# A change to a kernel

A Trainium2 kernel in raw Bass. Each change is traced through the code before it is run; then its result is given, and at the end why.

## The inputs

From the reference program:

~~~python
D_MODEL = 1024
BATCH = 1
SEQ = 256
DEPTH = 2
CHUNK = 64
Q_BLOCK = 128
NORM_EPS = 1e-6
N_MIXERS = 2
N_GDN_LAYERS = (DEPTH + 1) // 2
N_MLA_LAYERS = DEPTH // 2
GDN_K_HEADS = D_MODEL // 128
GDN_V_HEADS = 2 * GDN_K_HEADS
GDN_HEAD_K = 128
GDN_HEAD_V = 128
GDN_CONV = 4
GDN_KEY_DIM = GDN_K_HEADS * GDN_HEAD_K
GDN_VAL_DIM = GDN_V_HEADS * GDN_HEAD_V
GDN_CONV_DIM = 2 * GDN_KEY_DIM + GDN_VAL_DIM
GDN_IN_DIM = GDN_CONV_DIM + GDN_VAL_DIM + 2 * GDN_V_HEADS
MLA_HEADS = D_MODEL // 128
MLA_Q_RANK = 3 * D_MODEL // 8
MLA_KV_RANK = D_MODEL // 4
MLA_NOPE = 128
MLA_ROPE = 64
MLA_V = 128
MLA_IN_DIM = MLA_Q_RANK + MLA_KV_RANK + MLA_ROPE
ROPE_BASE = 10000.0
D_FF = -(-8 * D_MODEL // (3 * 256)) * 256
HEAD_DIM = 64
ROPE_THETA = 10000.0
BLOCK = 128
NEG_INF = -1e30
DA_HEADS = D_MODEL // (2 * HEAD_DIM)
DA_QK = DA_HEADS * 2 * HEAD_DIM
DA_V = DA_HEADS * 2 * HEAD_DIM
WINDOW = 128
SW_HEADS = D_MODEL // HEAD_DIM
SW_KV_HEADS = 4
SW_GROUP = SW_HEADS // SW_KV_HEADS
def setup_inputs(seed=0):
    out = dict(first_inputs(seed))
    for name, value in second_inputs(seed + 1).items():
        if name != "x":
            out[name + "_2"] = value
    return out
def setup_inputs(seed=0):
    import zlib
    import numpy as np
    out = dict(_drawn_inputs(seed))
    spreads = {}
    factors = {'gdn_out_norm': 2.866,
     'mla_q_norm': 8.0,
     'mla_kv_norm': 6.503,
     'ffn_norm_2': 3.323,
     'da_q_norm_2': 5.159,
     'da_k_norm_2': 5.117,
     'da_subln_2': 3.762,
     'kv_norm_2': 8.0,
     'k_norm_2': 8.0,
     'sw_q_norm_2': 8.0,
     'sw_sinks_2': 24.132}
    for name, (base, spread) in spreads.items():
        noise = np.random.default_rng([zlib.crc32(name.encode()), seed]).standard_normal(out[name].shape)
        drawn = base * np.exp(spread * noise) if base else spread * noise
        out[name] = __import__('jax').numpy.asarray(drawn.astype(out[name].dtype))
    for name, factor in factors.items():
        out[name] = (out[name] * factor).astype(out[name].dtype)
    return out
~~~

## The kernel

This version passes the check below. Parts that the changes do not touch are left out, as marked.

~~~python
from contextlib import ExitStack
import math
import concourse.bass as bass
from concourse import mybir
F32 = mybir.dt.float32
F32R = mybir.dt.float32r
I32 = mybir.dt.int32
BF16 = mybir.dt.bfloat16
ALU = mybir.AluOpType
ACT = mybir.ActivationFunctionType
AX_X = mybir.AxisListType.X
P = 128
SEQ = 256
T = SEQ // P
# ... lines 15 to 21 left out
KH, VH, GD = 8, 16, 128
QKV = (2 * KH + VH) * GD
VAL = VH * GD
QKV_TILES = QKV // P
TAPS = 4
GH = 4
GROUPS = VH // GH
GA = GH // 2
GROUP_TILES = 2 * GA + GH
LEVELS = 7
STEPS = (LEVELS - 1) // 2
# ... lines 33 to 52 left out
for _name, _cols in [("gdn_a_log", VH), ("gdn_dt_bias", VH), ("da_lambda_2", 4 * HD), ("da_q_norm_2", 2 * HD), ("da_k_norm_2", 2 * HD),
# ... lines 54 to 60 left out
for _name, _cols in [("ident", P), ("cum", P), ("ones", P), ("incl", P), ("level", LEVELS * P),
# ... lines 62 to 65 left out
class Signals:
    def __init__(self, sem):
        self.x_loaded = [sem(f"x_loaded{t}") for t in range(T)]
        self.gates_loaded = sem("gates_loaded")
        self.angles_loaded = sem("angles_loaded")
        self.levels_loaded = sem("levels_loaded")
        self.late_loaded = sem("late_loaded")
        self.rows_loaded = sem("rows_loaded")
        self.stored = sem("stored")
        self.seeded = sem("seeded")
        self.table_psum = sem("table_psum")
        self.table_ready = sem("table_ready")
        self.angles = sem("angles")
        self.rope_ready = sem("rope_ready")
        self.act_step = sem("act_step")
        self.dve_step = sem("dve_step")
        self.pool_step = sem("pool_step")
        self.w_hi = sem("w_hi")
        self.w_lo = sem("w_lo")
        self.piece_used = sem("piece_used")
        self.hi = sem("hi")
        self.ffn_hi = sem("ffn_hi")
        self.ffn_prod = sem("ffn_prod")
        self.ffn_mm = sem("ffn_mm")
        self.ffn_tp = sem("ffn_tp")
        self.xT_psum = sem("xT_psum")
        self.xg_ready = sem("xg_ready")
        self.h_hi = sem("h_hi")
        self.h_lo = sem("h_lo")
        self.ssq_done = sem("ssq_done")
        self.rs_done = sem("rs_done")
        self.y_ready = sem("y_ready")
        self.out_ready = sem("out_ready")
        self.ba_psum = sem("ba_psum")
        self.qup_psum = sem("qup_psum")
        self.kvup_psum = sem("kvup_psum")
        self.lat_hi = sem("lat_hi")
        self.x_ready = sem("x_ready")
        self.sq_done = sem("sq_done")
        self.inv_done = sem("inv_done")
        self.rstd_done = sem("rstd_done")
        self.hn_v = sem("hn_v")
        self.sums = sem("sums")
        self.half_sum = sem("half_sum")
        self.tp_psum = sem("tp_psum")
        self.tp_v = sem("tp_v")
        self.tp_a = sem("tp_a")
        self.ffn_sg = sem("ffn_sg")
        self.ffn_act = sem("ffn_act")
        self.conv_done = sem("conv_done")
        self.silu_done = sem("silu_done")
# ... lines 117 to 124 stand in the diff
        self.gl_ready = sem("gl_ready")
        self.gcum_psum = sem("gcum_psum")
        self.gcum_ready = sem("gcum_ready")
        self.eg_ready = sem("eg_ready")
        self.kq_psum = sem("kq_psum")
        self.kq_sq = sem("kq_sq")
        self.beta_ready = sem("beta_ready")
        self.scales_ready = sem("scales_ready")
        self.gb_psum = sem("gb_psum")
        self.diff_ready = sem("diff_ready")
        self.dexp_ready = sem("dexp_ready")
        self.d_ready = sem("d_ready")
        self.kk_psum = sem("kk_psum")
        self.qk_psum = sem("qk_psum")
        self.at_ready = sem("at_ready")
        self.qk_ready = sem("qk_ready")
        self.y0_ready = sem("y0_ready")
        self.gx_psum = sem("gx_psum")
        self.gx_ready = sem("gx_ready")
        self.steps_summed = sem("steps_summed")
        self.p_psum = sem("p_psum")
        self.p_ready = sem("p_ready")
        self.q_psum = sem("q_psum")
        self.less_ready = sem("less_ready")
        self.w_psum = sem("w_psum")
        self.w_ready = sem("w_ready")
        self.r_psum = sem("r_psum")
        self.gy_ready = sem("gy_ready")
        self.v_psum = sem("v_psum")
        self.vt_ready = sem("vt_ready")
        self.u_psum = sem("u_psum")
        self.vd_ready = sem("vd_ready")
        self.s_psum = sem("s_psum")
        self.s_ready = sem("s_ready")
        self.ks_psum = sem("ks_psum")
        self.qs_psum = sem("qs_psum")
        self.qs_read = sem("qs_read")
        self.r_ready = sem("r_ready")
        self.vn1_ready = sem("vn1_ready")
        self.o_psum = sem("o_psum")
        self.g_end = sem("g_end")
        self.og_sq = sem("og_sq")
        self.og_ready = sem("og_ready")
        self.og_psum = sem("og_psum")
        self.og_hi = sem("og_hi")
        self.og_lo = sem("og_lo")
        self.kr_copied = sem("kr_copied")
        self.kr_ready = sem("kr_ready")
        self.lss_done = sem("lss_done")
# ... lines 174 to 208 left out
    def __init__(self, sem, name, rounds, scale, masks, dv, by=None):
# ... lines 210 to 219 left out
        self.eng, self.sem, self.n, self.turn = eng, sem, 0, 0
# ... lines 221 to 224 left out
    def wait(self):
        self.eng.wait_ge(self.sem, self.turn + self.n)
    def begin(self, i, per):
        self.start, self.per = self.n, per
# ... lines 229 to 233 left out
def program(nc, a, out):
    with ExitStack() as ctx:
        def sb(name, cols, dt=F32, rows=P):
            return ctx.enter_context(nc.sbuf_tensor(name, [rows, cols], dt))
        def sem(name):
            return ctx.enter_context(nc.semaphore(name))
        s = Signals(sem)
        psum = ctx.enter_context(nc.psum_tensor("psum", [P, 8 * HALF], F32))
        B = [psum[:, i * HALF:(i + 1) * HALF] for i in range(8)]
# ... lines 243 to 274 left out
        def const(name):
            at, cols = CONST[name]
            return consts[:, at:at + cols]
        ident, ones = const("ident"), const("ones")
        LEVEL_AT, MASKS_AT = CONST["level"][0], CONST["mask_mla"][0]
# ... lines 280 to 316 left out
        a_ba = add([piece(a["gdn_w_in"], 0, KC, QKV + VAL, 2 * VH)])
# ... lines 318 to 327 left out
        a_gout = add_projection(a["gdn_w_out"], VH)
# ... lines 329 to 374 left out
            return g_x[:, t, 0:GH // 2, :].rearrange("p q (e n) -> p (q e) n", e=2)
        g_p = take(T, GH, P)
        cv = take(4, SEQ)
        ba_rows = cell(SEQ)
        ba = cell(T * 2 * VH).rearrange("p (t n) -> p t n", t=T)
        beta = cell(T * VH).rearrange("p (t n) -> p t n", t=T)
        gl = cell(T * VH).rearrange("p (t n) -> p t n", t=T)
        gcum = cell(T * VH).rearrange("p (t n) -> p t n", t=T)
        ed0 = cell(VH)
        neg_eg1, eg1 = cell(VH), cell(VH)
        tmp32 = [cell(T * VH).rearrange("p (t n) -> p t n", t=T) for _ in range(3)]
        kq_ssq = [cell(2 * T * GA) for _ in range(2)]
        kq_root = [cell(2 * T * GA) for _ in range(2)]
        k_len, k_inv, q_inv = ([cell(T * GA) for _ in range(2)] for _ in range(3))
        beta_k = [cell(T * GH) for _ in range(2)]
        oss, oss_root = ([cell(T * GH) for _ in range(2)] for _ in range(2))
        l_cat = view(arena, 0, T, LAT)
        l_kr2 = view(arena, 1408, T, 2, ROPE)
        l_krT = view(arena, 1664, SEQ)
        l_qr = view(arena, 1920, T, LH, ROPE)
        l_qnT = view(arena, 2944, LH, SEQ)
        l_knT = view(arena, 4992, LH, SEQ)
        l_v = view(arena, 7040, T, LH, 129)
        l_cqT = view(parts, 9104, 2, QR // P, SEQ)
        l_ckvT = view(parts, 10640, 2, KVR // P, SEQ)
        l_squares = view(work, 2048, T, QR + KVR)
        l_qrT = view(work, 7936, LH // 2, SEQ)
        lss, lat_rs = cell(2 * T), cell(2 * T)
        at_o = view(work, 0, T, D)
        at_oT = view(parts, 0, 2, 8, SEQ)
        at_s = view(work, 5632, 2, 2, 3 * P)
        at_pT = view(work, 7168, 2, 3 * P)
        at_maps = view(work, 4096, T, 2, P)
        nmax, esum, erecs = ([cell(4).rearrange("p (t j) -> p t j", t=T) for _ in range(2)] for _ in range(3))
        esink = [cell(4).rearrange("p (t j) -> p t j", t=T) for _ in range(4)]
        scratch = view(work, 6400, 4096)
        qk_sq = view(work, 6400, 2, T, HALF)
        rot = view(work, 8448, 4, T, HALF // 2)
        d_qk = view(arena, 0, T, 2048)
        d_v = view(arena, 4096, T, DA_HEADS, 129)
        d_qT = view(arena, 6160, 8, SEQ)
        d_kT = view(arena, 8208, 8, SEQ)
        w_k = view(arena, 4096, T, SW_KV, HD)
        w_v = view(arena, 4608, T, SW_KV, HD + 1)
        w_k2 = view(arena, 5128, T, SW_KV, 2, HD)
        w_qT = view(arena, 6152, 8, SEQ)
        w_q = view(arena, 8200, T, D)
        w_kT = view(arena, 10248, SW_KV, SEQ)
        sw_squares = view(work, 2048, 3, T, HALF)
        q_by = cell(T * 16).rearrange("p (t n) -> p t n", t=T)
# ... lines 425 to 430 stand in the diff
        posf = cell(4)
        rotary = view(work, 11264, 3, 2 * T, 32)
        ang, turn_, m1 = rotary[:, 0, :, :], rotary[:, 1, :, :], rotary[:, 2, :, :]
        def masks_of(at, heads):
            return const("level")[:, at * P:(at + 1) * P].unsqueeze(1).to_broadcast([P, heads, P])
        def per_head(vec, n=GD):
            return vec.unsqueeze(2).to_broadcast([P, vec.shape[1], n])
        def by_head(flat):
            return flat.rearrange("p (h n) -> p h n", h=GH)
        def both(v):
            return v.rearrange("p t h n -> p (t h) n")
        def g_step(g, step, t):
            return (g * STEPS + step) * T + t + 1
        def later_blocks(v, step, first):
            n = 2 << (2 * step)
            if len(v.shape) == 2:
                return v.rearrange("p (b m) -> p b m", m=4 * n)[:, :, first * n:4 * n]
            return v.rearrange("p h (b m) -> p h b m", m=4 * n)[:, :, :, first * n:4 * n]
        def packed(flat, step, first):
            n = 2 << (2 * step)
            cols = P * (4 - first) // 4
            return flat[:, 0:GH * cols].rearrange("p (h b m) -> p h b m", h=GH, m=(4 - first) * n)
        def tile_bank(i):
            return B[(6, 7, 5)[i % 3] if i < 7 else 6 + i % 2][:, 0:SEQ]
        def kv_latents():
            return [(l_ckvT[:, :, n, :], 4, n * SEQ, gain("mla_kv_norm", n)) for n in range(KVR // P)]
        def q_latents():
            return [(l_cqT[:, :, n, :], 4 + n // 2, (n % 2) * SEQ, gain("mla_q_norm", n)) for n in range(QR // P)]
        NORM_GAINS = {0: ("norm_mix", 0), 1: ("norm_ffn", 0), 2: ("norm_mix", 8), 3: ("norm_ffn", 8),
                      5: ("attn_norm_2", 0), 6: ("ffn_norm_2", 0), 7: ("attn_norm_2", 8), 8: ("ffn_norm_2", 8)}
        TURN = {k: n for n, k in enumerate(sorted(NORM_GAINS)[1:])}
        GAINED = {k: n for n, k in enumerate(k for k in TURN if k != 7)}
        WEIGHT_GAINS = {n0 + r: [GAIN_AT[name] + row + 2 * (r % 4) + q for q in range(2)]
                        for n0, count, name, row in ((a_kv, 4, "kv_norm_2", 0), (a_swq, 8, "attn_norm_2", 8)) for r in range(count)}
        MAGIC = 1597463007.0
        ROUND = 1.5 * 2.0 ** 23
        TWO_PI = (6.28125, 0.00193500518798828125, 3.0199159819567e-07)
        PI_IN = 3.1415925
        def piece_slot(slots, n):
            k, cols, _ = pieces[n]
            return slots[n % len(slots)][:, 0:k * cols]
        def gain_row(k, h):
            name, row = NORM_GAINS[k]
            at = GAIN_AT[name] + row + 4 * h
            return gains[:, at:at + 4].unsqueeze(2).to_broadcast([P, 4, P])
        def turned_tiles(dst, b, t, h):
            return dst[:, b, 4 * h:4 * h + 4, t * P:(t + 1) * P]
        def quads(flat):
            return flat.rearrange("p (k n) -> p k n", k=4)
        def pairs(flat):
# ... lines 481 to 487 left out
        def split_high(act, n):
# ... lines 489 to 493 left out
            if n in WEIGHT_GAINS:
                for q, row in enumerate(WEIGHT_GAINS[n]):
                    half = slice(q * HALF, (q + 1) * HALF)
# ... lines 497 to 501 left out
        def split_low(dve, n):
# ... lines 503 to 505 left out
            if n in WEIGHT_GAINS:
                for q, row in enumerate(WEIGHT_GAINS[n]):
                    half = slice(q * HALF, (q + 1) * HALF)
# ... lines 509 to 530 left out
        def fill_bank(pe, call, n):
# ... lines 532 to 534 left out
            for src, col in call.fills[n][0]:
                rows, cols = src.shape[0], src.shape[1]
                last = nc.tensor.transpose(bank[0:cols, col:col + rows], src, ident[0:rows, 0:rows])
# ... lines 538 to 575 left out
        def pair_fills(source, dst, tiles, by=None):
# ... lines 577 to 610 left out
        def keys_of(t):
            return slice(t * P, t * P + (t + 1) * P)
# ... lines 613 to 621 left out
        def rotate_gained(own, tt, src, dst, tables, steps=(0, 1, 2), read=None):
# ... lines 623 to 625 left out
            for step in steps[:]:
                if step < 2:
                    for q in (2 * step, 2 * step + 1):
                        own(tt(m[q], (x1, x2, x2, x1)[q], tables[q].unsqueeze(2).to_broadcast([P, src.shape[1], n, 32]), ALU.mult))
# ... lines 630 to 640 left out
        def rotate_maps(own, tt, at, side):
            x1, x2 = (at.rearrange("p t (h m two n) -> p t h m two n", m=2, two=2, n=32)[:, :, :, :, e, :] for e in range(2))
            m = [rot[:, q, :, :].rearrange("p t (h m n) -> p t h m n", m=2, n=32) for q in range(4)]
            for q, xx in enumerate((x1, x2, x2, x1)):
                for t in range(T):
                    table = da_tables[:, side, q, t, :, :].unsqueeze(1).to_broadcast([P, 4, 2, 32])
# ... lines 647 to 659 left out
        def rotate_chunk(own, tt, src, dst, pairs=halves_of, table=1):
            n = src.shape[2]
            c, si = (rope[:, table, f, :, :].unsqueeze(2).to_broadcast([P, T, n, 32]) for f in range(2))
# ... lines 663 to 690 left out
        def _(pe):
            mm = nc.tensor.matmul
            def first_norm():
                for t in range(T):
                    pe.wait_ge(s.hn_v, t + 1)
                    for n, (ins, _) in enumerate(tp_norm0.fills):
                        for src, col in ins[t::T]:
                            last = nc.tensor.transpose(B[n][:, col:col + P], src, ident)
                        if t:
                            last.then_inc(s.tp_psum, 1)
            def turn_x(k, t):
                pe.wait_ge(s.x_ready, 2 * TURN[k] + t + 1)
                for h in range(2):
                    for q in range(4):
                        f = 4 * h + q
                        last = nc.tensor.transpose(B[4 + 2 * t + h][:, q * P:(q + 1) * P], x[:, t, f * P:(f + 1) * P], ident)
# ... lines 707 to 709 left out
            def mm3(out, lhs, rhs, start, stop):
                mm(out, lhs[0], rhs[0], start=start, stop=False)
                mm(out, lhs[0], rhs[1], start=False, stop=False)
                return mm(out, lhs[1], rhs[0], start=False, stop=stop)
# ... lines 714 to 769 left out
                    if n == 0 and second:
                        second()
                    part(n, 1).then_inc(s.piece_used, 1)
                for t in range(T):
                    if k is None and t:
                        last_halves(pr, src)
                        continue
                    for n in range(pr.pieces - TAIL, pr.pieces):
                        if ready and t == 0:
                            ready(n)
                        last = part(n, t)
                        if t:
                            last.then_inc(s.piece_used, 1)
                            if k and n == pr.pieces - TAIL:
                                turn_x(k, 0)
                    if t == 0:
                        last.then_inc(s.sums, 1)
            def tile(i):
                n = tile_piece[i]
                w = [slot[:, :].rearrange("p (k n) -> p k n", k=KC) for slot in (w_high[n % SPLIT], w_low[n % SPLIT])]
                if i >= 3:
                    pe.wait_ge(s.conv_done, i - 2 if i < 8 else i - 1)
                if i % GROUP_TILES < 2 and i >= 2 * GROUP_TILES:
                    pe.wait_ge(s.z_silu, 2 * (i // GROUP_TILES - 2) + i % 2 + 1)
                pe.wait_ge(s.w_lo, n + 1)
                for k in range(KC):
                    last = mm3(tile_bank(i), [w[b][:, k, :] for b in range(2)],
                               [hT[:, b, k, :] for b in range(2)], k == 0, k == KC - 1)
                last.then_inc(s.piece_used, 1)
            def z_quarter(g, r):
                w = landed(pe, z_piece[g] + r)
                for t in range(T):
                    if r == 0:
                        if g + 1 < GROUPS:
                            pe.wait_ge(s.conv_done, GROUP_TILES * (g + 1) + 7 + t)
                        else:
                            pe.wait_ge(s.z_silu, 2 * (g - 1) + t + 1)
                    for j in range(2):
                        last = mm3(B[6 + t][:, :], [hT[:, b, 2 * r + j, t * P:(t + 1) * P] for b in range(2)],
                                   [w[b][:, j, :] for b in range(2)], r + j == 0, 2 * r + j == KC - 1)
                last.then_inc(s.piece_used, 1)
            def beta_and_gate():
                w = landed(pe, a_ba)
                for k in range(KC):
                    if k % 2 == 0:
                        emptied(pe, tp_norm0.base + k // 2)
                    last = mm3(B[4][0:2 * VH, 0:SEQ], [w[b][:, k, :] for b in range(2)],
                               [hT[:, b, k, :] for b in range(2)], k == 0, k == KC - 1)
                last.then_inc(s.piece_used, 1)
            def turned_masks():
# ... lines 820 to 832 stand in the diff
                            last = nc.tensor.transpose(B[(4 if g else 2) + a_][:, (t * GA + q) * P:(t * GA + q + 1) * P],
# ... lines 834 to 846 stand in the diff
                if g:
                    pe.wait_ge(s.kq_sq, g + 1)
                else:
                    pe.wait_ge(s.conv_done, 6)
                for a_, done in ((0, s.kk_psum), (GA, s.qk_psum)):
                    for t in range(T):
                        for q in range(GA):
                            last = mm(B[4 + a_ // GA][:, (t * GA + q) * P:(t * GA + q + 1) * P], qkvT[:, g, q, t * P:(t + 1) * P],
                                      qkvT[:, g, a_ + q, t * P:(t + 1) * P], start=True, stop=True)
                    last.then_inc(done, 1)
            def turned_v(g):
                pe.wait_ge(s.silu_done, 4 * g + 4)
                if g:
                    pe.wait_ge(s.g_end, g)
                else:
                    pe.wait_ge(s.kq_sq, 1)
                for t in range(T):
                    for h in range(GH):
                        last = nc.tensor.transpose(B[2 + t][:, h * P:(h + 1) * P],
                                                   qkvT[:, g, 2 * GA + h, t * P:(t + 1) * P], ident)
                last.then_inc(s.v_psum, 1)
            def turned_y(g, t):
                for h in range(GH):
                    last = nc.tensor.transpose(B[t][:, h * P:(h + 1) * P], g_y[:, t, h, :], ident)
                last.then_inc(s.gx_psum, 1)
            def turned_outputs(g, bank):
                pe.wait_ge(s.og_ready, g + 1)
                if g < GROUPS - 1:
                    pe.wait_ge(s.vt_ready, 4 * g + 8)
                for q in range(GA):
                    for e in range(2):
                        for t in range(T):
                            at = (2 * q + e) * P
                            last = nc.tensor.transpose(B[bank + q][:, e * SEQ + t * P:e * SEQ + (t + 1) * P],
                                                       gd_o[g][:, t, at:at + P], ident)
                    last.then_inc(s.og_psum, 1)
            def heads(bank, lhs, rhs, done):
                for h in range(GH):
                    last = mm(B[bank][:, h * P:(h + 1) * P], lhs(h), rhs(h), start=True, stop=True)
                last.then_inc(done, 1)
            def inverse_step(g, step):
                def each_head(t, rhs, of_bank, ready, done):
                    pe.wait_ge(ready, g_step(g, step, t))
                    for h in range(GH):
                        last = mm(of_bank(B[t])[:, h], g_p[:, t, h, :], rhs(t, h), start=True, stop=True)
                    last.then_inc(done, 1)
                for t in range(T):
                    pe.wait_ge(s.gx_ready, g_step(g, step, t))
                    for h in range(GH):
                        last = mm(B[t][:, h * P:(h + 1) * P], g_at[:, t, h, :], g_x[:, t, h, :], start=True, stop=True)
# ... lines 897 to 943 left out
            def group(g):
# ... lines 945 to 948 left out
                else:
                    pe.wait_ge(s.diff_ready, 1)
                for t in range(T):
                    turned_y(g, t)
                for step in range(STEPS):
                    inverse_step(g, step)
                    if step < STEPS - 1:
# ... lines 956 to 959 left out
                pe.wait_ge(s.gy_ready, g_step(g, STEPS - 1, 1))
# ... lines 961 to 980 left out
            def ffn(F, k, after=None):
# ... lines 982 to 991 left out
                def turn_hidden(c):
                    for t in range(T):
                        pe.wait_ge(s.ffn_prod, at + 2 * c + t + 1)
                        for q in range(2):
                            last = nc.tensor.transpose(bank(c, t)[:, q * P:(q + 1) * P], sg[:, c % 2, t, q * P:(q + 1) * P], ident)
# ... lines 997 to 1024 left out
            def attention(A, q, k, v, outs=None, ready=None, first_in=None, late=((2, 0), (3, 2)), beside=None, again=None, second=None):
                def scores(i):
                    u = i % 2
                    for t in range(T):
                        for n in range(len(q(i, 0, t))):
                            for j in range(2):
                                mm(B[2 * u + j][:, keys_of(t)], q(i, j, t)[n], k(i, j, t)[n], start=(n == 0), stop=False)
                        for j in range(2):
                            tiles_ = [(kt, A.masks[1 if kt == t else 0]) for kt in range(t + 1)]
                            tiles_ = [(kt, shade) for kt, shade in tiles_ if shade is not None]
                            for n, (kt, shade) in enumerate(tiles_):
                                last = mm(B[2 * u + j][:, (t + kt) * P:(t + kt + 1) * P], ident_b, shade, start=False,
                                          stop=(n == len(tiles_) - 1))
                    last.then_inc(A.scores, 1)
                def turned_maps(i):
                    for j in range(2):
                        pe.wait_ge(A.exps, i * 2 + j + 1)
                        for n in range(3):
                            last = nc.tensor.transpose(B[4 + j][:, n * P:(n + 1) * P], at_s[:, i % 2, j, n * P:(n + 1) * P], ident)
                        last.then_inc(A.pT_psum, 1)
                def values(i):
# ... lines 1046 to 1048 left out
                    for j in range(2):
                        pe.wait_ge(A.pT, i * 2 + j + 1)
                        for t in range(T):
                            for kt in range(t + 1):
                                last = mm(B[6 + t][:, j * wide:(j + 1) * wide], at_pT[:, j, (t + kt) * P:(t + kt + 1) * P],
# ... lines 1054 to 1071 left out
                        again()
                        scores(i + 2)
                        continue
                    if i + 2 < A.rounds:
                        scores(i + 2)
                    elif outs and i == A.rounds - 1:
                        turned_out(0)
                        turned_out(1)
                    values(i)
                if not outs:
                    return None
                def outputs_in(n):
                    for m, at in late:
                        if n == at:
                            turned_out(m)
                    if n % 2 == 0:
                        emptied(pe, outs.base + n // 2)
                return outputs_in
            def all_written(A):
                return lambda: pe.wait_ge(A.end, A.rounds)
            def idle_products(n):
                for _ in range(n):
                    mm(B[7][:, 0:P], zeros, zeros, start=True, stop=True)
            pe.wait_ge(s.seeded, 1)
            idle_products(20)
            pe.wait_ge(s.rows_loaded, 16 * 3)
            nc.tensor.transpose(B[4][:, 0:N_GAINS], work[0:N_GAINS, 0:P], ident[0:N_GAINS, 0:N_GAINS]).then_inc(s.table_psum, 1)
            nc.tensor.transpose(B[5][:, 0:P], work[:, P:2 * P], ident).then_inc(s.table_psum, 1)
            first_norm()
            idle_products(4)
            pe.wait_ge(s.table_ready, 2)
            beta_and_gate()
            tile(0)
            pe.wait_ge(s.ba_copied, 1)
            for t in range(T):
                last = nc.tensor.transpose(B[1][:, t * 2 * VH:(t + 1) * 2 * VH], ba_rows[0:2 * VH, t * P:(t + 1) * P],
                                           ident[0:2 * VH, 0:2 * VH])
            last.then_inc(s.ba_psum, 1)
            tile(1)
            tile(2)
            pe.wait_ge(s.gates_loaded, 32)
            pe.wait_ge(s.gl_ready, 1)
            mm(B[4][:, 0:T * VH], const("cum"), gl.rearrange("p t n -> p (t n)"), start=True, stop=True)
            mm(B[4][:, T * VH:T * VH + VH], ones, gl[:, 0, :], start=True, stop=True).then_inc(s.gcum_psum, 1)
            gate_rows(0)
            tile(3)
            turned_masks()
            tile(4)
            tile(5)
            turned_kq(0)
# ... lines 1122 to 1127 stand in the diff
                group(g)
            def outputs_in(n):
                if n == 9:
                    turned_outputs(GROUPS - 1, 0)
                if n == 12:
                    pe.wait_ge(s.og_lo, 2 * GROUPS)
            projection(a_gout, outputs, 1, outputs_in, done=4)
            ffn(ffns[0], 1, 2)
            def turned_latents(to, first, tiles, done):
                pe.wait_ge(s.latn_ready, done)
                for t in range(T):
                    for n in range(tiles):
                        last = nc.tensor.transpose(B[4 + n // 2][:, (n % 2) * SEQ + t * P:(n % 2) * SEQ + (t + 1) * P],
                                                   l_cat[:, t, first + n * P:first + (n + 1) * P], ident)
                    if to:
                        last = nc.tensor.transpose(B[5][:, t * P:(t + 1) * P], l_kr2[:, t, :, :].rearrange("p a n -> p (a n)"), ident)
                last.then_inc(s.latT_psum, 1)
            def keys_in(r):
                if r == 3:
                    pe.wait_ge(s.kr_ready, 1)
                    turned_latents(True, QR, KVR // P, 1)
            def keys_up(c):
                w = [[v_[:, 0, :].rearrange("p (h m n) -> p h m n", h=4, m=2) for v_ in landed(pe, a_kvup + 2 * c + k)] for k in range(2)]
                for n in range(2):
                    if c and n == 0:
                        pe.wait_ge(s.latn_ready, 2)
                    for q in range(2):
                        for k in range(2):
                            last = mm3(B[[6, 7, 2, 3][2 * c + n]][:, q * SEQ:(q + 1) * SEQ], [w[k][b][:, 2 * n + q, 0, :] for b in range(2)],
                                       [l_ckvT[:, b, k, :] for b in range(2)], k == 0, k == 1)
                    last.then_inc(s.kvup_psum, 1)
                return w
            def values_up(c, w):
                for t in range(T):
                    if c:
                        pe.wait_ge(s.kn_ready, t + 1)
                    for k in range(2):
                        last = mm3(B[6 * c + t][:, :], [l_ckvT[:, b, k, t * P:(t + 1) * P] for b in range(2)],
                                   [w[k][b][:, :, 1, :] for b in range(2)], k == 0, k == 1)
                        if t == T - 1:
                            last.then_inc(s.piece_used, 1)
            def queries_up(c):
                w = [[v_[:, 0, :].rearrange("p (h n) -> p h n", h=4) for v_ in landed(pe, a_qup + 3 * c + k)] for k in range(3)]
                for t in range(T):
                    pe.wait_ge(s.v_ready, 2 * c + t + 1)
                    for k in range(3):
                        last = mm3(B[6 * c + t][:, 0:SEQ], [l_cqT[:, b, k, t * P:(t + 1) * P] for b in range(2)],
                                   [w[k][b][:, :, NOPE:NOPE + ROPE] for b in range(2)], k == 0, k == 2)
                last.then_inc(s.qup_psum, 1)
# ... lines 1177 to 1275 left out
        def _(act):
# ... lines 1277 to 1373 left out
            act.dma_start(const("inv_freq"), a["consts"][:, N_CONST - 32:N_CONST]).then_inc(s.angles_loaded, 16)
# ... lines 1375 to 1401 left out
            def squares_kq(g):
                act.wait_ge(s.kq_psum, g + 1)
                if g:
                    act.wait_ge(s.r_psum, g_step(g - 1, STEPS - 1, 1))
# ... lines 1406 to 1410 left out
            def gate_diff(g):
                act.wait_ge(s.gb_psum, g + 1)
                for t in range(T):
                    for h in range(GH):
                        n = g * GH + h
                        last = f(g_d[:, t, h, :], B[(4 if g else 0) + t][:, h * P:(h + 1) * P], ACT.Relu, scale=-1.0,
                                 bias=gcum[:, t, n:n + 1])
                last.then_inc(s.diff_ready, 1)
            def gate_exp(g):
                act.wait_ge(s.diff_ready, g + 1)
# ... lines 1421 to 1460 left out
            f(tmp32[2], ba[:, :, 0:VH], ACT.Exp, scale=-1.0)
# ... lines 1462 to 1464 left out
            act.dma_start(const("level"), a["consts"][:, LEVEL_AT:MASKS_AT]).then_inc(s.levels_loaded, 16)
# ... lines 1466 to 1471 left out
            f(eg1, gcum[:, 1, :], ACT.Exp).then_inc(s.eg_ready, 1)
# ... lines 1473 to 1527 left out
            for g in range(GROUPS):
# ... lines 1529 to 1531 left out
                for step in range(STEPS):
                    copy_w(g, step)
                    beside_level(g, 2 * step + 1)
                    if step < STEPS - 1:
# ... lines 1536 to 1694 left out
        def _(dve):
# ... lines 1696 to 1814 left out
            def attention(A, write, sink=False, turned=None, beside=None, between=None, ended=None):
                outs, sums = outputs_of(A)
                def maxima(i):
# ... lines 1818 to 1825 left out
                    each = sinks[:, 2 * i:2 * i + 2].unsqueeze(1).to_broadcast([P, T, 2])
# ... lines 1827 to 1859 left out
            def per_map(e, dv):
                return e.unsqueeze(3).to_broadcast([P, T, 2, dv])
# ... lines 1862 to 1867 left out
            def scaled(c, src, n, before):
                dve.wait_ge(s.hss_ready, before + c + 1)
                return tt(groups(src), groups(src), chunk_stat(c, n).unsqueeze(3).to_broadcast([P, T, n, HD]), ALU.mult)
            def rotate(x1, x2, o1, o2, table, t, n):
                c = rope[:, table, 0, t, :].unsqueeze(1).to_broadcast([P, n, 32])
                si = rope[:, table, 1, t, :].unsqueeze(1).to_broadcast([P, n, 32])
# ... lines 1874 to 1900 left out
            v.tensor_copy(ba_rows[0:2 * VH, :], B[4][0:2 * VH, 0:SEQ]).then_inc(s.ba_copied, 1)
# ... lines 1902 to 1918 left out
            def key_scales(g):
# ... lines 1920 to 1926 left out
                for t in range(T):
                    last = tt(beta_k[u][:, t * GH:(t + 1) * GH].rearrange("p (q e) -> p q e", q=GA),
                              beta[:, t, g * GH:(g + 1) * GH].rearrange("p (q e) -> p q e", q=GA),
                              k_inv[u][:, t * GA:(t + 1) * GA].unsqueeze(2).to_broadcast([P, GA, 2]), ALU.mult)
# ... lines 1931 to 1943 left out
            def gate_causal(g):
                dve.wait_ge(s.dexp_ready, g + 1)
                tt(both(g_d), both(g_d), const("incl").unsqueeze(1).to_broadcast([P, T * GH, P]), ALU.mult).then_inc(s.d_ready, 1)
# ... lines 1947 to 1959 left out
            def first_y(g):
                own.wait()
                tt(both(g_y), ident.unsqueeze(1).to_broadcast([P, T * GH, P]), both(g_p), ALU.subtract).then_inc(s.y0_ready, 1)
            def query_products(g):
                dve.wait_ge(s.qk_psum, g + 1)
                dve.wait_ge(s.d_ready, g + 1)
                for t in range(T):
                    for q in range(GA):
                        n = t * GA + q
                        last = tt(g_qk[:, t, 2 * q:2 * q + 2, :], B[5][:, n * P:(n + 1) * P].unsqueeze(1).to_broadcast([P, 2, P]),
# ... lines 1970 to 1973 left out
                dve.wait_ge(s.og_sq, g + 1)
                own(ts(sums, sums, 1.0 / GD, EPS, ALU.mult, ALU.add))
                own.wait()
                own(root_of(oss_root[g % 2], sums))
            def gated(g):
                dve.wait_ge(s.z_silu, 2 * g + 2)
                own.wait()
                for t in range(T):
                    for h in range(GH):
                        at = gd_o[g][:, t, h * GD:(h + 1) * GD]
                        n = t * GH + h
                        last = stt(at, at, oss_root[g % 2][:, n:n + 1], gd_z[g][:, t, h * GD:(h + 1) * GD], ALU.mult, ALU.mult)
                last.then_inc(s.og_ready, 1)
            def outputs_low(g, bank):
                for q in range(GA):
                    dve.wait_ge(s.og_hi, GA * g + q + 1)
                    hi, lo = (gd_oT[:, g, b, 2 * q:2 * q + 2, :] for b in range(2))
                    stt(lo, pairs(B[bank + q][:, :]), gain("gdn_out_norm", 0), hi.bitcast(F32), ALU.mult, ALU.subtract).then_inc(s.og_lo, 1)
            dve.wait_ge(s.gates_loaded, 32)
            for n in range(2):
                own(tt(lam_row[:, 128 * n:128 * n + 64], lam_row[:, 128 * n:128 * n + 64], lam_row[:, 128 * n + 64:128 * n + 128], ALU.mult))
            own.wait()
            for n in range(2):
                last = v.reduce_sum(lam[:, n:n + 1], lam_row[:, 128 * n:128 * n + 64], AX_X)
            last.then_inc(s.lam_sums, 1)
            split_low(dve, a_ba + SPLIT)
            dve.wait_ge(s.ba_psum, 1)
            own(v.tensor_copy(ba.rearrange("p t n -> p (t n)"), B[1][:, 0:T * 2 * VH]))
            own.wait()
            own(tt(tmp32[0], ba[:, :, VH:2 * VH], dtb.unsqueeze(1).to_broadcast([P, T, VH]), ALU.add))
            own.wait()
            stt(tmp32[1], tmp32[0], -1.0, tmp32[0], ALU.mult, ALU.max).then_inc(s.ba_abs, 1)
            conv(0)
            dve.wait_ge(s.lam_ready, 1)
            own(tt(lam[:, 2:3], lam[:, 1:2], lam[:, 0:1], ALU.subtract))
            own.wait()
            own(ts(lam[:, 3:4], lam[:, 2:3], -LAMBDA_INIT, None, ALU.add))
            own.wait()
            dve.wait_ge(s.ba_act, 1)
            own(stt(tmp32[0], tmp32[0], 0.0, tmp32[1], ALU.max, ALU.add))
            own(ts(beta, tmp32[2], 1.0, None, ALU.add))
            own.wait()
            own(v.reciprocal(beta, beta))
            stt(gl, tmp32[0], -1.0, alog.unsqueeze(1).to_broadcast([P, T, VH]), ALU.mult, ALU.mult).then_inc(s.gl_ready, 1)
            split_low(dve, tile_piece[0] + SPLIT)
            tiles(1)
            dve.wait_ge(s.gcum_psum, 1)
            own(v.tensor_copy(gcum.rearrange("p t n -> p (t n)"), B[4][:, 0:T * VH]))
            own.wait()
# ... lines 2023 to 2030 stand in the diff
            tiles(4)
            tiles(5)
            key_scales(0)
# ... lines 2034 to 2039 stand in the diff
            other_scales(0)
            def beside_level(g, lv):
                more = g + 1 < GROUPS
                at = GROUP_TILES * (g + 1)
                if lv == 1:
                    if g:
                        split_low(dve, z_piece[g - 1] + 2 + SPLIT)
                        split_low(dve, z_piece[g - 1] + 3 + SPLIT)
                    query_products(g)
                    if g and more:
                        tiles(at)
                elif lv == 2:
                    if more:
                        if g == 0:
                            tiles(at)
                        tiles(at + 1)
                    if g:
                        output_roots(g - 1)
                    if more:
                        tiles(at + 2)
                elif lv == 3:
                    if more:
                        tiles(at + 3)
                    if g:
                        gated(g - 1)
                    if more:
                        tiles(at + 4)
                elif lv == 4 and more:
                    tiles(at + 5)
                elif lv == 5:
                    if more:
                        tiles(at + 6)
                    if g:
                        outputs_low(g - 1, 2)
                    if more:
                        gate_causal(g + 1)
                elif lv == 6 and more:
                    tiles(at + 7)
                if not more and 3 <= lv:
                    split_low(dve, z_piece[g] + lv - 3 + SPLIT)
            for g in range(GROUPS):
                for step in range(STEPS):
                    for t in range(T):
                        dve.wait_ge(s.p_psum, g_step(g, step, t))
                        tt(g_p[:, t, :, :], by_head(B[t][:, :]), masks_of(1 + step, GH), ALU.mult).then_inc(s.p_ready, 1)
                    for t in range(T):
                        dve.wait_ge(s.q_psum, g_step(g, step, t))
                        yt = later_blocks(g_y[:, t, :, :], step, 1)
                        tt(yt, yt, packed(B[t], step, 1), ALU.subtract).then_inc(s.less_ready, 1)
# ... lines 2089 to 2218 left out
            def output_norm(b):
# ... lines 2220 to 2225 left out
                by = y.rearrange("p (t h) -> p t h", t=T).unsqueeze(3).to_broadcast([P, T, 4, 128])
# ... lines 2227 to 2245 left out
            def keys_roped():
                by = chunk_stat(1, SW_KV).unsqueeze(3).to_broadcast([P, T, SW_KV, HD])
# ... lines 2248 to 2303 left out
        def _(pool):
# ... lines 2305 to 2310 left out
            for n in range(4):
                own(ts(ang[:, n, :], const("inv_freq"), posf[:, n:n + 1], None, ALU.mult))
# ... lines 2313 to 2333 left out
            doubled = const("level")[:, P:LEVELS * P].rearrange("p (step two n) -> p step two n", two=2, n=P)
# ... lines 2335 to 2337 left out
            copy(ident_b, ident)
            copy(shade_mla, const("mask_mla")[:, 0:P])
            copy(shade_causal, const("mask_da")[:, 0:P])
            copy(shade_window, const("mask_sw")[:, P:2 * P]).then_inc(s.shades_ready, 1)
            pool.wait_ge(s.shades_ready, 1)
            pool.wait_ge(s.rope_ready, 1)
            for side, name in enumerate(("da_q_norm_2", "da_k_norm_2")):
                g1, g2 = (vector(name).rearrange("p (m two n) -> p m two n", m=2, two=2)[:, :, e, :].unsqueeze(1).to_broadcast([P, T, 2, 32])
                          for e in range(2))
                for q, (by, angle) in enumerate(((g1, 0), (g2, 1), (g2, 0), (g1, 1))):
                    last = tt(da_tables[:, side, q, :, :, :], rope[:, 1, angle, :, :].unsqueeze(2).to_broadcast([P, T, 2, 32]), by, ALU.mult)
            last.then_inc(s.tables_made, 1)
            def roped(chunks, gains_, before):
                for c, gain_ in enumerate(gains_):
# ... lines 2352 to 2354 left out
                    own(tt(at, at, gain_.unsqueeze(1).unsqueeze(1).to_broadcast([P, T, HALF // wide, wide]), ALU.mult))
# ... lines 2356 to 2359 left out
            for side, name in enumerate(("k_norm_2", "sw_q_norm_2")):
                g1, g2 = (vector(name)[:, 32 * e:32 * e + 32].unsqueeze(1).to_broadcast([P, T, 32]) for e in range(2))
# ... lines 2362 to 2367 left out
def constants():
# ... lines 2369 to 2372 left out
        at, cols = CONST[name]
        out[:, at:at + cols] = value
    put("ident", np.eye(P))
    put("cum", r[:, None] <= r[None, :])
    put("incl", r[:, None] <= r[None, :])
    put("ones", 1.0)
    put("level", np.concatenate([((r[None, :] >> n) % 2 == 1) & ((r[:, None] >> n) == (r[None, :] >> n) - 1)
# ... lines 2380 to 2411 left out
~~~

## The check

Each version is built for the chip and then run in the instruction-level simulator with its race detector on. The run must end, and the outputs must be finite and agree with the reference within bounds. A version can fail by a data race, a semaphore race, a deadlock, NaN or inf, wrong values, a read of memory that it has not written, or a refusal by the build. The simulator fills memory that was never written with NaN and refuses most reads of bytes that still belong to an earlier tile. The race detector takes semaphore waits and drains, with what follows from them, as order. Queue order serves between TensorE's matmuls and transposes, except in the row-tile case below; on another engine it does not order a compute instruction's write after an earlier compute instruction's read, whatever the distance. It also counts as data races, when nothing orders them, two engines on one PSUM bank and 32-partition quadrant, reads included; two matmuls from different row tiles of one tiling mode into one bank and quadrant; and two Pool instructions in which different Q7 cores both read or both write the same 16 partitions, the cores being counted from each operand's start partition. A wait on an engine's compute instruction covers its earlier compute instructions. Most reads of SBUF or PSUM bytes last written under another tensor's name are refused, padding included.

## Change 1, to the kernel above

~~~diff
--- before.py
+++ after.py
@@ -117,8 +117,8 @@
         self.tap_done = sem("tap_done")
         self.z_silu = sem("z_silu")
         self.shades_ready = sem("shades_ready")
-        self.mask_psum = sem("mask_psum")
-        self.mask_ready = sem("mask_ready")
+        self.turned_psum = sem("turned_psum")
+        self.turned_ready = sem("turned_ready")
         self.ba_copied = sem("ba_copied")
         self.ba_abs = sem("ba_abs")
         self.ba_act = sem("ba_act")
@@ -425,6 +425,7 @@
         hss = cell(64)
         out_rs = cell(2 * 4 * T).rearrange("p (b n) -> p b n", b=2)
         lam = cell(4)
+        gate_columns, gate_lines = (const("level")[:, n * P:(n + 1) * P] for n in (4, 6))
         warm = cell(8)
         seed = cell(32)
         zeros = view(work, 4096, P)
@@ -820,13 +821,13 @@
                 pe.wait_ge(s.steps_summed, 1)
                 for step in range(STEPS):
                     last = nc.tensor.transpose(B[2][:, step * P:(step + 1) * P], const("level")[:, (2 * step + 1) * P:(2 * step + 2) * P], ident)
-                last.then_inc(s.mask_psum, 1)
+                last.then_inc(s.turned_psum, 1)
             def turned_kq(g):
                 pe.wait_ge(s.silu_done, 4 * g + 2)
                 if g:
                     pe.wait_ge(s.diff_ready, g + 1)
                 else:
-                    pe.wait_ge(s.mask_ready, 1)
+                    pe.wait_ge(s.turned_ready, 1)
                 for a_ in range(2):
                     for t in range(T):
                         for q in range(GA):
@@ -834,13 +835,20 @@
                                                        qkvT[:, g, a_ * GA + q, t * P:(t + 1) * P], ident)
                 last.then_inc(s.kq_psum, 1)
             def gate_rows(g):
-                pe.wait_ge(s.gl_ready, 1)
                 if g:
                     pe.wait_ge(s.qk_ready, g)
+                    pe.wait_ge(s.turned_ready, 3)
+                else:
+                    pe.wait_ge(s.gl_ready, 1)
                 for t in range(T):
                     for h in range(GH):
-                        last = mm(B[(4 if g else 0) + t][:, h * P:(h + 1) * P],
-                                  gl[:, t, g * GH + h:g * GH + h + 1].to_broadcast([P, P]), const("cum"), start=True, stop=True)
+                        if g:
+                            rows = slice(64 * (h % 2), 64 * (h % 2) + 64)
+                            at = 64 * (h % 2) + t * VH + g * GH + h
+                            last = mm(B[4 + t][:, h * P:(h + 1) * P], ident[rows, at:at + 1].to_broadcast([64, P]), gate_lines[rows, :],
+                                      start=True, stop=True)
+                        else:
+                            last = mm(B[t][:, h * P:(h + 1) * P], gl[:, t, h:h + 1].to_broadcast([P, P]), const("cum"), start=True, stop=True)
                 last.then_inc(s.gb_psum, 1)
             def products(g):
                 pe.wait_ge(s.silu_done, 4 * g + 2)
@@ -1122,6 +1130,9 @@
             tile(6)
             pe.wait_ge(s.gcum_ready, 1)
             products(0)
+            pe.wait_ge(s.turned_ready, 2)
+            pe.wait_ge(s.diff_ready, 1)
+            nc.tensor.transpose(B[1][:, 0:P], gate_columns, ident).then_inc(s.turned_psum, 1)
             for i in range(7, 10):
                 tile(i)
             for g in range(GROUPS):
@@ -2023,8 +2034,13 @@
             tt(ed0, B[4][:, T * VH:T * VH + VH], gcum[:, 0, :], ALU.subtract).then_inc(s.gcum_ready, 1)
             tiles(2)
             tiles(3)
-            dve.wait_ge(s.mask_psum, 1)
-            v.tensor_copy(const("level")[:, P:(1 + STEPS) * P], B[2][:, 0:STEPS * P]).then_inc(s.mask_ready, 1)
+            dve.wait_ge(s.turned_psum, 1)
+            v.tensor_copy(const("level")[:, P:(1 + STEPS) * P], B[2][:, 0:STEPS * P]).then_inc(s.turned_ready, 1)
+            own(v.memset(gate_columns, 0.0))
+            own.wait()
+            for at in (0, 64):
+                last = v.tensor_copy(gate_columns[:, at:at + T * VH], gcum.rearrange("p t n -> p (t n)"))
+            last.then_inc(s.turned_ready, 1)
             gate_causal(0)
             dve.wait_ge(s.eg_ready, 1)
             own(ts(neg_eg1, eg1, -1.0, None, ALU.mult))
@@ -2034,6 +2050,8 @@
             tiles(6)
             key_products(0)
             conv(7)
+            dve.wait_ge(s.turned_psum, 2)
+            v.tensor_copy(gate_lines, B[1][:, 0:P]).then_inc(s.turned_ready, 1)
             first_level(0)
             first_y(0)
             split_low(dve, tile_piece[7] + SPLIT)
~~~

### Trace

1. The hunks in order:
 - Signals: `mask_psum` and `mask_ready` become `turned_psum` and `turned_ready`.
 - New names `gate_columns` and `gate_lines`: blocks 4 and 6 of the constant `level`, columns 512..639 and 768..895 of that constant.
 - `turned_masks` and `turned_kq`: semaphore names only.
 - `gate_rows`: for g > 0 the product over `gl` and `cum` becomes a K=64 product of an `ident` column with `gate_lines`, into B[4+t]. The wait on `gl_ready` stays only for g = 0, and a wait on `turned_ready` 3 is new.
 - PE main line: after `products(0)`, a transpose of `gate_columns` into B[1], incrementing `turned_psum`.
 - DVE: memset of `gate_columns` and two copies of `gcum` into it, raising `turned_ready` to 2.
 - DVE after `conv(7)`: a copy of B[1] into `gate_lines`, raising `turned_ready` to 3.

2. Are blocks 4 and 6 still needed as masks? `level` has LEVELS = 7 blocks, 0 to 6. Pool views blocks 1..6 as three pairs in `doubled`. `turned_masks` waits `s.steps_summed` and transposes blocks `2 * step + 1`, that is 1, 3 and 5. DVE copies the result into blocks 1..3 (`P:(1 + STEPS) * P`, columns 128..511). Later reads use `masks_of(1 + step, GH)`, blocks 1, 2 and 3. Block 4 starts at column 512, so neither the new writes nor the mask copy overlap. No printed later read touches blocks 4 or 6.

3. Can the memset of block 4 meet Pool's earlier access to it? DVE has passed `dve.wait_ge(s.turned_psum, 1)`. That increment is on a PE transpose issued after `pe.wait_ge(s.steps_summed, 1)`. The chain Pool, PE, DVE orders the summing first. Block 6, written later still on DVE, is covered by the same chain.

4. On DVE, `own(v.memset(gate_columns, 0.0))` followed by `own.wait()` orders the memset before the two copies. The copies write columns 0..31 and 64..95 (T * VH = 32), which are disjoint. `gcum` was copied under `own`, with an `own.wait()` after it. The final copy carries the increment, and a wait on an engine's compute instruction covers its earlier compute ones, so `turned_ready` >= 2 covers all of `gate_columns`. Every column holds either zero or data before PE reads it.

5. The semaphore counts: `turned_psum` is raised only by PE, first in `turned_masks` and then by the new transpose, giving 1 and 2. `turned_ready` is raised only by DVE, at the mask copy, the column copies and the line copy, giving 1, 2 and 3. The waits 1 (`turned_kq(0)`), 2 (the new transpose) and 3 (`gate_rows`, g > 0) each match one increment in one engine's order. No wait can be met by a different increment.

6. Does the new transpose into B[1] hit a reader? B[1] last held `gate_rows(0)` data for t = 1, read by ACT in `gate_diff(0)`, whose final instruction increments `diff_ready`. PE waits `s.diff_ready` at 1 before the transpose. Between it and the DVE copy PE runs `tile(7)`..`tile(9)`; `tile_bank` gives banks 7, 6 and 7 for them (`6 + i % 2`), so B[1] is not rewritten there. The next printed writer is `turned_y(0, 1)`. DVE makes y in `first_y(0)` after the copy out of B[1], but lines 945 to 948 are left out, so the exact wait before `turned_y` is unseen; no conclusion is rested on it.

7. Can a cycle arise? PE's transpose needs `turned_ready` 2, which DVE gives before `tiles(4)`, and `diff_ready` 1, which ACT gives from `gb_psum` 1 and earlier gates. DVE's wait on `turned_psum` 2 comes after `conv(7)`; PE issues the transpose before `tile(7)`, so nothing DVE does after that wait is needed by the transpose. `turned_ready` 3 needs that transpose and, through `conv(7)`, also `tile(7)`, both of which PE issues before `gate_rows(1)`. No cycle appears in the printed lines.

8. Are the values of the new product right? `gate_lines[c, n]` is `gate_columns[n, c]`, which is `gcum` at position n for column c. For h even, `rows` is 0:64 and `at = t * 16 + g * 4 + h`, at most 16 + 12 + 2 = 30. For h odd, `rows` is 64:128 and `at` is at most 64 + 16 + 12 + 3 = 95. In both cases row `at` lies inside `rows`, so the `ident` column has exactly one 1 within the slice. The output [m, n] is `gcum[n]` of head g * 4 + h on tile t for every m. The old product of `gl` with `cum` gave the same cumulative sum. Shapes are [64, 128] by [64, 128], output 128 x 128. Values close as equal.

9. Are the operands legal? Both operands start at partition 0 or at partition 64. The Trainium skill's TensorE page allows start partitions 0, 32, 64 and 96 for row positions. `ident[rows, at:at + 1].to_broadcast([64, P])` is a stationary operand in SBUF with a zero free step, as the `gl` column was. The output is fp32 PSUM, one quarter of a bank.

10. What does alternating `rows` do to the array? Run the loop for g = 1, t = 0. The four matmuls all write B[4]:
 - h = 0: rows 0..63, row tile at 0, columns 0..127.
 - h = 1: rows 64..127, row tile at 64, columns 128..255.
 - h = 2: rows 0..63, columns 256..383.
 - h = 3: rows 64..127, columns 384..511.
Each output spans all 128 partitions, so all four quadrants of bank 4. For t = 1 the same happens in B[5], and again for g = 2 and g = 3.

11. Is anything between h = 0 and h = 1 that orders them? The loop body holds only `mm(...)`; the waits `s.qk_ready` and `s.turned_ready` stand before the loop, and the sole increment `last.then_inc(s.gb_psum, 1)` stands after it. Queue order is the only candidate. The Trainium skill's PSUM page says that different row tiles may not access the same PSUM bank at the same time, that software must synchronise them, and that writes from two row tiles of one mode into one bank and quadrant collide. Disjoint columns do not help, since the rule goes by bank and quadrant. The check excludes row tiles from the order that the TensorE queue gives. Both matmuls use 64-row tiles with 128 output partitions, one tiling mode, so the pair collides.

12. Does the original avoid this? There the contraction was the full 128 rows, one row tile, so queue order served. For g = 0 the new code keeps that full-height form, so the first collision comes at `gate_rows(1)`.

13. Weighing: waits, counts, values and buffer reuse hold in the printed lines. The fault in step 11 is in straight-line code with no order between neighbours, so it is present on every schedule, in each of three groups and both tiles. The forecast is a data race on PSUM bank 4 between the h = 0 and h = 1 matmuls of `gate_rows(1)`.

Verdict before the run: it fails with a data race (chance of passing: 4 in 100).

### Result

The version failed with a data race.

~~~text
PsumBankConflict: PSUM bank conflict (core 0): PE WRITE(psum) and the earlier PE WRITE(psum) both use PSUM bank 4, partitions 0-31, and nothing orders them: the earlier instruction is PE instruction #395 and engine PE is only synchronized with PE instructions through #386. PSUM collision: two Tensor Engine matmuls from different row tiles (stationary operands at SBUF partitions 0 and 64, tiling mode 64x128) write the same PSUM bank quadrant (partitions 0-127 and 0-127) without ordering. The PE array runs different row tiles of one tiling mode concurrently; on trn2 this is NRT error 1004 (PSUM_COLLISION) at 4 or more fp32 columns per matmul and silently wrong sums at 1-2 columns.
Prior Instruction I-1498 :  PE Matmult wait:S[turned_ready]>=3 out=[dt.float32@psum_set+2048:[[4096, 128], [1, 128]]] in=[dt.float32@consts_set+1280:[[2592, 64], [1, 128]], dt.float32@consts_set+4:[[2592, 64], [0, 128]]] start_tensor_calc=True stop_tensor_calc=True tile_size=(64, 128) tile_position=(0, 0) 
Current Instruction I-1499 :  PE Matmult out=[dt.float32@psum_set+2176:[[4096, 128], [1, 128]]] in=[dt.float32@consts_set+167168:[[2592, 64], [1, 128]], dt.float32@consts_set+165957:[[2592, 64], [0, 128]]] start_tensor_calc=True stop_tensor_calc=True tile_size=(64, 128) tile_position=(64, 0) 
~~~

## Trying a fix

Step 11 found it: PE WRITE against PE WRITE in PSUM bank 4, tiling mode 64x128, is I-1498 (h = 0, tile position 0) against I-1499 (h = 1, position 64). Choosing the row half by `t` gives each bank one row tile; both column copies already hold every head.

~~~diff
--- before.py
+++ after.py
@@ -844,6 +844,6 @@
                     for h in range(GH):
                         if g:
-                            rows = slice(64 * (h % 2), 64 * (h % 2) + 64)
-                            at = 64 * (h % 2) + t * VH + g * GH + h
+                            rows = slice(64 * t, 64 * t + 64)
+                            at = 64 * t + t * VH + g * GH + h
                             last = mm(B[4 + t][:, h * P:(h + 1) * P], ident[rows, at:at + 1].to_broadcast([64, P]), gate_lines[rows, :],
                                       start=True, stop=True)
~~~

B[4] now gets only row tile 0 and B[5] only row tile 64, so queue order serves inside each bank. Index `at` reaches 15 for t = 0 and 95 for t = 1, inside its slice and the copied columns. Counts and space stay the same. The left-out lines could still hide a reader of blocks 4 or 6, or a later clash that the first message masked; both seem unlikely. Chance of passing: 88 in 100.

The patched version passed the check.

The pass confirms that one row tile per bank closes the conflict, and that no other failure which the check finds lay behind it; the patched version was not run on a chip. The patch cures the fault and adds no wait. It gives up the alternation of row tiles between neighbouring heads, so only h = 3 of t = 0 and h = 0 of t = 1 are neighbours on different tiles. The forecast's "unlikely" was a guess at left-out lines.

## Why change 1 failed

The deciding rule stands in the message and on the Trainium skill's PSUM page: row tiles of one tiling mode run concurrently, so queue order does not keep their writes to one bank and quadrant apart. Before the change each product contracted over all 128 rows, in one row tile, and queue order served.

A chip is harmed: the PSUM page measured error 1004 for such writes at 4 or more fp32 columns, and these have 128.

The trace in hindsight. Steps 10 and 11 decided it, and both hold. Step 3 credits Pool with raising `steps_summed`; that increment stands in a left-out part. Step 6 left the wait before `turned_y` open for the same reason, and step 2 speaks for printed reads only. The patched version's pass settles these doubts for the check, since it keeps the transposes, the reuse of blocks 4 and 6 and the semaphore counts. It also fits step 8's account of the values, with the row half now chosen by `t`. The trace named no second fault, and the run showed none.

To carry over. When a matmul's contraction is cut to part of the 128 rows at varying start partitions, list the row tile and the PSUM bank of each output. Two row tiles of one tiling mode that write one bank and quadrant need an order other than the TensorE queue, or separate banks or quadrants.
